# A change to a kernel

A Trainium2 kernel in raw Bass. Each change is traced through the code before it is run; then its result is given, and at the end why.

## The inputs

From the reference program:

~~~python
D_MODEL = 2048
BATCH = 1
SEQ = 256
DEPTH = 1
DEC_BATCH = 8
DEC_SEQ = 8
PAST_LEN = 2048
PAGE_SIZE = 128
MIX_WIDTH = D_MODEL
POOL_WIDTH = MIX_WIDTH // 2
POOL_WINDOWS = (2, 4, 8, 16)
POOL_GROUPS = len(POOL_WINDOWS)
POOL_GROUP_DIM = POOL_WIDTH // POOL_GROUPS
POOL_CACHE = max(POOL_WINDOWS) - 1
HG_WIDTH = MIX_WIDTH - POOL_WIDTH
HG_HEAD_DIM = 128
HG_HEADS = HG_WIDTH // HG_HEAD_DIM
CHUNK = 16
D_FF = ((8 * D_MODEL // 3 + 255) // 256) * 256
IN_COLS = POOL_WIDTH + 4 * HG_WIDTH
EPS = 1e-6
kernel_name = "hybrid_pool_hgrn2_decode_step"
_drawn_inputs = setup_inputs
def setup_inputs(seed: int = 0) -> dict:
    key = jax.random.key(seed)
    ks = jax.random.split(key, 20)
    nrm = lambda k, s, sc: jax.random.normal(k, s, jnp.float32) * sc
    return {
        "x_prompt": nrm(ks[0], (BATCH, SEQ, D_MODEL), 1.0),
        "x_sample": nrm(ks[1], (DEC_BATCH, DEC_SEQ, D_MODEL), 1.0),
        "cache_pool": nrm(ks[2], (DEPTH, DEC_BATCH, POOL_CACHE, POOL_WIDTH), 1.0),
        "state_hgrn": nrm(ks[3], (DEPTH, DEC_BATCH, HG_HEADS, HG_HEAD_DIM, HG_HEAD_DIM), 0.3),
        "lb_param": nrm(ks[4], (DEPTH + 1, HG_WIDTH), 0.1),
        "norm1": 1.0 + nrm(ks[5], (DEPTH, D_MODEL), 0.02),
        "w_in": nrm(ks[6], (DEPTH, D_MODEL, IN_COLS), D_MODEL ** -0.5),
        "w_pool": nrm(ks[7], (DEPTH, POOL_GROUPS, POOL_GROUP_DIM, POOL_GROUP_DIM), POOL_GROUP_DIM ** -0.5),
        "pool_scale": 1.0 + nrm(ks[8], (DEPTH, POOL_WIDTH), 0.02),
        "hg_norm": 1.0 + nrm(ks[9], (DEPTH, HG_WIDTH), 0.02),
        "w_o": nrm(ks[10], (DEPTH, MIX_WIDTH, D_MODEL), MIX_WIDTH ** -0.5),
        "norm2": 1.0 + nrm(ks[11], (DEPTH, D_MODEL), 0.02),
        "w_gate": nrm(ks[12], (DEPTH, D_MODEL, D_FF), D_MODEL ** -0.5),
        "w_up": nrm(ks[13], (DEPTH, D_MODEL, D_FF), D_MODEL ** -0.5),
        "w_down": nrm(ks[14], (DEPTH, D_FF, D_MODEL), D_FF ** -0.5),
        "norm_f": 1.0 + nrm(ks[15], (D_MODEL,), 0.02),
    }
def setup_inputs(seed=0):
    import zlib
    import numpy as np
    out = dict(_drawn_inputs(seed))
    spreads = {}
    factors = {'pool_scale': 5.481, 'hg_norm': 7.692, 'norm2': 4.665, 'norm_f': 2.739}
    for name, (base, spread) in spreads.items():
        noise = np.random.default_rng([zlib.crc32(name.encode()), seed]).standard_normal(out[name].shape)
        drawn = base * np.exp(spread * noise) if base else spread * noise
        out[name] = __import__('jax').numpy.asarray(drawn.astype(out[name].dtype))
    for name, factor in factors.items():
        out[name] = (out[name] * factor).astype(out[name].dtype)
    return out
~~~

## The kernel

This version passes the check below. Parts that the changes do not touch are left out, as marked.

~~~python
from contextlib import ExitStack
import concourse.bass as bass
from concourse import mybir
F32 = mybir.dt.float32
F32R = mybir.dt.float32r
BF16 = mybir.dt.bfloat16
U32 = mybir.dt.uint32
ALU = mybir.AluOpType
ACT = mybir.ActivationFunctionType
MUL, ADD, SUB = ALU.mult, ALU.add, ALU.subtract
P = 128
D = 2048
KD = D // P
HD = D // 2
TP, NB, TS = 256, 8, 8
NS = NB * TS
HB, HS = NB // 2, NS // 2
N = TP + NS
CH = 128
# ... lines 20 to 25 left out
HEADS = 8
# ... lines 27 to 32 left out
PARAMS = (("norm1", KD), ("norm2", KD), ("norm_f", KD), ("lb_param", 2 * HEADS),
          ("pool_scale", PW // P), ("hg_norm", HEADS))
C_ID = 0
C_AI = C_ID + P
C_MP = C_AI + P
C_MS = C_MP + LP * P
# ... lines 39 to 44 left out
QSTEP = 32
# ... lines 46 to 48 left out
def constant_table(np):
# ... lines 50 to 53 left out
    for level in range(LP):
        half, size = 2 ** level, 2 ** (level + 1)
# ... lines 56 to 59 left out
        if level < LS:
            c[:NS, C_MS + level * 32:C_MS + level * 32 + 32] = m[:NS, :32]
    for b in range(HB):
        for copy in range(3):
            c[copy * HS + b * TS:copy * HS + (b + 1) * TS, C_BM + b] = 1
# ... lines 65 to 75 stand in the diff
    wg_v, wu_v, wd_v = by_rows(w_gate[0]), by_rows(w_up[0]), by_rows(w_down[0])
    ctx = ExitStack()
    with ctx:
        def keep(name, shape, dt=F32):
            return ctx.enter_context(nc.sbuf_tensor(name, shape, dt))
# ... lines 81 to 85 left out
        def sem(name):
            return ctx.enter_context(nc.semaphore(name))
        x1 = keep("x_res", [P, KD, N])
        a_hi = keep("a_hi", [P, KD, N], F32R)
        a_lo = keep("a_lo", [P, KD, N], F32R)
        raw = keep("w_raw", [P, 2, KD * P])
        whi = keep("w_hi", [P, 2, KD * P], F32R)
        wlo = keep("w_lo", [P, 2, KD * P], F32R)
# ... lines 94 to 101 stand in the diff
        stat = keep("stat", [P, 12])
        lbt = keep("lb_tmp", [P, 6, HEADS])
        oss = keep("o_square_sums", [P, 3])
        epst = keep("eps_col", [P, 1])
        warm = keep("sqrt_warm", [P, 2])
        h_hi, h_lo = passing([("h_hi", [P, KB, N], F32R), ("h_lo", [P, KB, N], F32R)])
        bp_hi = keep("mp_hi", [P, HEADS, N], F32R)
# ... lines 109 to 113 left out
        xt, = passing([("xt", [P, 3, D], F32)])
# ... lines 115 to 145 left out
        zb, (SA, SB, SC, TV, TK, OT) = bank[:2], bank[2:]
        ident = cst[:, C_ID:C_ID + P]
        def pcol(name, i):
            at = 0
            for n, r in PARAMS:
                if n == name:
                    return par[:, bass.ds(i + at, 1)]
# ... lines 153 to 172 stand in the diff
        pool_mm, mp_hi_s, mp_lo_s, st_tr, st_copied, out_done = (
            sem(n) for n in ("pool_mm", "mp_hi_s", "mp_lo_s", "st_tr", "st_copied", "out_done"))
        zf_tanh, f_ready, prod_ready, q_ready, qr_ready, qm_ready, kx_ready, km_ready = (
            sem(n) for n in ("zf_tanh", "f_ready", "prod_ready", "q_ready", "qr_ready", "qm_ready", "kx_ready",
                             "km_ready"))
        v_tr, k_tr, vt_ready, kt_ready, vm_ready, sc_mm, sc_put, put_go = (
            sem(n) for n in ("v_tr", "k_tr", "vt_ready", "kt_ready", "vm_ready", "sc_mm", "sc_put", "put_go"))
        v3_hi, v3_lo, k3_lo = (sem(n) for n in ("v3_hi", "v3_lo", "k3_lo"))
        st_mm, s1_ready, s2_ready, s2_stored, sdec_ready, sn_mm, sn_ready, sn_stored = (
            sem(n) for n in ("st_mm", "s1_ready", "s2_ready", "s2_stored", "sdec_ready", "sn_mm", "sn_ready", "sn_stored"))
        o_mm, o_squared, o_std, o_rec, o_scaled, o_back = (
            sem(n) for n in ("o_mm", "o_squared", "o_std", "o_rec", "o_scaled", "o_back"))
        g_act, gated, gm_hi, gm_lo, oss_fill, qm_zero = (
            sem(n) for n in ("g_act", "gated", "gm_hi", "gm_lo", "oss_fill", "qm_zero"))
        x1_sq, x1_acc, h2_hi, h2_lo = (sem(n) for n in ("x1_sq", "x1_acc", "h2_hi", "h2_lo"))
        ffn_mean, gate_act, hid_ready, hid_hi, hid_lo = (
            sem(n) for n in ("ffn_mean", "gate_act", "hid_ready", "hid_hi", "hid_lo"))
        x2_scaled, x2_sq, x2_acc, last_sq, y_tr, y_copied, y_rec, y_mean, y_early, y_scaled_a, y_scaled_v = (
            sem(n) for n in ("x2_scaled", "x2_sq", "x2_acc", "last_sq", "y_tr", "y_copied", "y_rec", "y_mean", "y_early", "y_scaled_a",
                             "y_scaled_v"))
        block = ctx.enter_context(nc.Block())
# ... lines 194 to 200 stand in the diff
            return both.rearrange("p (k u c) -> p k u c", u=2, c=P)
        def side_by_side(w, chunk):
            return w[:, :, CHUNKS[chunk][0] * P:CHUNKS[chunk][1] * P].rearrange("p u (k c) -> p k u c", c=P)
        CHUNKS = ((0, 2), (2, 4), (4, 8), (8, 12), (12, 16))
# ... lines 205 to 212 stand in the diff
        def blocks_of(ap, level, n):
            return ap[:, 0:n].rearrange("p (m a j) -> p m a j", a=2, j=2 ** level)
        def times(level, n, lo, t0=0):
            m, m0 = n // 2 ** (level + 1), t0 // 2 ** (level + 1)
# ... lines 217 to 233 left out
        def facing(ap, level, j):
            size = 2 ** (level + 1)
            return bass.AP(ap.tensor, ap.offset + HS * j + 2 ** level,
                           [ap.ap[0], [CH + HS * (CH // HS - 1 - 2 * j), NC], [size, HS // size], [1, 2 ** level]])
        def facing_out(ap, level, j):
            return bass.AP(ap.tensor, ap.offset + HS // 2 * j,
                           [ap.ap[0], [(CH + HS * (CH // HS - 1 - 2 * j)) // 2, NC], [2 ** level, HS // 2 ** (level + 1)],
# ... lines 241 to 265 stand in the diff
                after(sp, lo_ready, 2 * n - 6)
# ... lines 267 to 288 stand in the diff
                for k in range(2):
                    load(2 * i + k, k, win_v, (0, KD), (2 * i + k) * P)
            sp.dma_start(pool_sample[0, :, 0:CACHE - TS, :], cache_pool[0, :, TS:CACHE, :]).then_inc(out_done, 16)
            with sp.Fori(0, HEADS) as h:
                for j, part in enumerate((2, 1, 3, 4)):
                    load(H0 + 4 * h + j, j % 2, win_v, (0, KD), part * PW + h * P)
            with sp.Fori(0, KD // 2) as i:
# ... lines 296 to 304 left out
            for i, (t, cols) in enumerate(Y_DVE):
                sp.wait_ge(y_scaled_v, i + 1)
                if t < 2:
                    sp.dma_start(y_prompt[0, t * P:(t + 1) * P, cols], yt[:, t, cols]).then_inc(out_done, 16)
                else:
                    store_samples(sp, 0)
            sp.wait_ge(s2_stored, 16 * HEADS)
            sp.wait_ge(sn_stored, 16 * HEADS)
            sp.wait_ge(out_done, 16 * (3 + len(Y_DVE) + 1 + len(Y_ACT)))
        @block.tensor
        def _(pe):
            def unit(n, par_, rhs, halves=HALF, between=(None, None), tile_wait=None,
# ... lines 317 to 319 left out
                for p, (k0, k1) in enumerate(halves):
                    pe.wait_ge(hi_ready, 2 * n + p - 3)
                    pe.wait_ge(lo_ready, 2 * n + p - 3)
                    for k in range(k0, k1):
# ... lines 324 to 326 left out
                        cols = slice(k * P, (k + 1) * P)
# ... lines 328 to 343 left out
            def h_rhs(k):
                return h_hi[:, k, :], h_lo[:, k, :]
            def to_all(out_bank, signal):
                pe.matmul(out_bank[:, 0:TP].rearrange("p (c t) -> p c t", c=2)[:, 0, :], ones[:, :], dg[:, 0:P],
# ... lines 348 to 381 stand in the diff
                cols = slice(k * P, (k + 1) * P)
                for chunk in range(5):
                    if k == CHUNKS[chunk][0]:
                        pe.wait_ge(first_hi, chunk + 1)
                        pe.wait_ge(first_lo, chunk + 1)
                for u in range(2):
                    out = zb[u][:, 0:N]
                    pe.matmul(out, whi[:, u, cols], a_hi[:, k, :], start=(k == 0), stop=False)
                    pe.matmul(out, whi[:, u, cols], a_lo[:, k, :], start=False, stop=False)
                    last = pe.matmul(out, wlo[:, u, cols], a_hi[:, k, :], start=False, stop=(k == KD - 1))
                    if u == 0 and k == HALF[0][1] - 1:
# ... lines 393 to 408 stand in the diff
                    cols = slice((2 * g + c) * P, (2 * g + c + 1) * P)
                    last = pe.transpose(OT[:, c * P:c * P + NB * CACHE], cache_t[:, cols],
                                        ident[0:NB * CACHE, 0:NB * CACHE])
                last.then_inc(cache_tr, 1)
# ... lines 413 to 418 left out
            def pool_product(g):
                pe.wait_ge(wp_loaded, 16)
                pe.wait_ge(pooled_ready, g + 1)
                for ct, bk in enumerate((SA, SB)):
                    if g >= 1:
                        pe.wait_ge(mp_lo_s, 2 * (g - 1) + ct + 1)
                    for kc in range(2):
                        last = pe.matmul(bk[:, 0:N], wp[:, g, kc, ct * P:(ct + 1) * P], pooled[:, kc, :],
# ... lines 427 to 433 stand in the diff
                pool_states(0)
            def fourth_end():
                pool_states(1)
                pool_product(0)
# ... lines 438 to 445 stand in the diff
            unit(U0 + 6, 0, a_rhs, between=(sixth_mid, None))
            unit(U0 + 7, 1, a_rhs, between=(None, lambda: pool_product(2)))
            def rec_scores(r, n):
                pe.wait_ge(kx_ready, (LP + 1) * (r + 1))
                after(pe, k3_lo, r)
                pe.transpose(TK[:, 0:P], kp[:, 0:CH], ident)
                pe.transpose(TK[:, P:TP], kp[:, CH:TP], ident)
                pe.transpose(TK[0:NS, TP:TP + P], ks[LS], ident).then_inc(k_tr, 1)
# ... lines 454 to 458 left out
                def level(bk, at, l):
                    for j in range(CH // HS):
                        keys_of = km[l][:, HS * j:HS * (j + 1)]
                        rows = bk[HS * j:HS * (j + 1), at:at + P]
# ... lines 463 to 465 left out
                        else:
                            c, half = (j % 2, 32) if l == 5 else (j // 2, 64)
# ... lines 468 to 485 left out
                for l in range(LS):
                    for i in range(2):
                        t0, at = TP + HS * i, N + 32 * l + HS // 2 * i
# ... lines 489 to 498 left out
                pe.transpose(TV[0:NS, TP:TP + P], vv[:, TP:N], ident).then_inc(v_tr, 1)
            def rec_s0(r):
                pe.wait_ge(s0_loaded, 16 * (r + 1))
                pe.wait_ge(qm_ready, r + 1)
                out = OT[:, TP:TP + P]
                for i in range(2):
                    for j in range(NB // 2):
                        b = 2 * j + i
                        at = QSTEP * b - TS * i
# ... lines 508 to 532 left out
            def rec_back(r):
# ... lines 534 to 536 left out
                pe.transpose(OT[:, TP:TP + P], tm[:, 2, :], ident).then_inc(o_back, 1)
# ... lines 538 to 552 left out
            def part_of(j, k0, k1, used=0):
                for k in range(k0, k1):
# ... lines 555 to 558 left out
                    cols = slice(k * P, (k + 1) * P)
# ... lines 560 to 588 left out
            def rms_second():
                pe.wait_ge(x1_acc, KD)
                pe.matmul(TV[:, 0:N], ones[:, :], acc[:, :], start=True, stop=True).then_inc(stat_mm, 1)
            def ffn(b, first, final):
# ... lines 593 to 603 left out
                def y_tiles(j, par_, half):
                    def go():
                        pe.wait_ge(x2_scaled, j + 1)
                        after(pe, y_copied, j - 1)
                        bk = (SA, SB)[par_]
# ... lines 609 to 632 left out
                if final:
                    def column_means(out_bank, src, signal):
# ... lines 635 to 638 left out
                        last.then_inc(signal, 1)
# ... lines 640 to 652 left out
        def _(act):
            def split_hi(n, par_, halves=HALF):
                act.wait_ge(raw_loaded[par_], 8 * (n - par_) - 16)
                for p, tiles in enumerate(halves):
                    hi_piece(n, par_, p, tiles)
            def hi_piece(n, par_, p, tiles):
                k0, k1 = tiles
# ... lines 660 to 676 stand in the diff
                               accum_out=stat[0:rows, at:at + 1]).then_inc(ss_ready, 1)
            def first_piece(chunk):
# ... lines 679 to 709 stand in the diff
                act.wait_ge(cache_tr, g + 1)
                after(act, pooled_ready, g - 1)
                act.wait_ge(pad_zero, 1)
                for c in range(2):
                    seqs = uu[:, g % 2, c, CACHE + TP:UW].rearrange("p (b t) -> p b t", b=NB)[:, :, 0:CACHE]
                    last = act.activation(seqs, OT[:, c * P:c * P + NB * CACHE].rearrange("p (b t) -> p b t", b=NB),
                                          ACT.Copy)
# ... lines 717 to 728 left out
            def state_copy(g):
                act.wait_ge(st_tr, g + 1)
                act.activation(st_new[:, g * TP:(g + 1) * TP], TK[0:NS + CACHE, 0:TP], ACT.Copy).then_inc(st_copied, 1)
            def pool_hi(g):
                for ct, bk in enumerate((SA, SB)):
                    j = 2 * g + ct
                    act.wait_ge(pool_mm, j + 1)
                    act.activation(bp_hi[:, j, :], bk[:, 0:N], ACT.Copy, scale=pcol("pool_scale", j)).then_inc(mp_hi_s, 1)
# ... lines 737 to 754 left out
            def forget(h, n):
                act.wait_ge(unit_read, n + 1)
                act.activation(zf[:, :], zf[:, :], ACT.Tanh, scale=0.5).then_inc(zf_tanh, 1)
# ... lines 758 to 760 left out
                act.activation(tl[0][:, :, 1:3], zf[:, :].rearrange("p (m a) -> p m a", a=2), ACT.Identity,
                               bias=lbt[:, 3, bass.ds(h, 1)], scale=lbt[:, 5, bass.ds(h, 1)]).then_inc(f_ready, 1)
# ... lines 763 to 775 left out
            def rec_tokens(r):
# ... lines 777 to 779 left out
                sample_rows(k3, TK, (0, 2)).then_inc(kt_ready, 1)
                act.wait_ge(v_tr, r + 1)
                act.activation(vt[:, 0:2, :], TV[:, 0:TP].rearrange("p (c v) -> p c v", c=2), ACT.Copy)
                act.activation(vt[0:NS, 2, :], TV[0:NS, TP:TP + P], ACT.Copy).then_inc(vt_ready, 1)
                sample_rows(v3, TV, (0, 1)).then_inc(v3_hi, 1)
            def rec_squares(r, silu_next=True):
# ... lines 786 to 793 left out
                act.activation(stat[:, 0:3], oss[:, :], ACT.Sqrt, bias=epst[:, 0:1], scale=1.0 / P).then_inc(o_std, 1)
# ... lines 795 to 801 left out
            def decayed(r):
                act.wait_ge(s0_loaded, 16 * (r + 1))
# ... lines 804 to 809 left out
            def load_s0(h):
                act.wait_ge(o_mm, h)
                act.wait_ge(sdec_ready, h)
                act.dma_start(s0[:, :, :], state_hgrn[0, :, bass.ds(h, 1), :, :].rearrange("b o k v -> k (b o) v"))\
                   .then_inc(s0_loaded, 16)
# ... lines 815 to 821 left out
            def gate_split(h):
                act.wait_ge(gated, h + 1)
                act.activation(bh_hi[:, h, :], ga[:, :], ACT.Copy).then_inc(gm_hi, 1)
# ... lines 825 to 882 left out
            def hidden_hi(c, j):
                act.wait_ge(hid_ready, c + 1)
                act.activation(h_hi[:, j, :], hid[:, :], ACT.Copy).then_inc(hid_hi, 1)
            def ffn(b, first, final):
# ... lines 887 to 892 left out
                if first:
                    split_hi(n0 + 1, 1)
                    act.wait_ge(stat_mm, 1)
                    act.activation(sg[:, :], TV[:, 0:N], ACT.Sqrt, bias=epst[:, 0:1], scale=1.0 / D).then_inc(rms_std, 1)
# ... lines 897 to 905 left out
                def y_part(j, par_, half):
# ... lines 907 to 909 left out
                    act.activation(sample_pair(j, half)[:, half * NS:(half + 1) * NS], x2[:, par_, TP:N], ACT.Copy,
                                   scale=pcol("norm_f", j)).then_inc(x2_scaled, 1)
                def y_copy(j, par_, half):
                    act.wait_ge(y_tr, j + 1)
                    bk = (SA, SB)[par_]
# ... lines 915 to 960 left out
            for i, (t, cols) in enumerate(Y_ACT):
                act.activation(yt[:, t, cols], yt[:, t, cols], ACT.Copy, scale=stat[:, 3 + t:4 + t]).then_inc(y_scaled_a, 1)
                act.wait_ge(y_scaled_a, i + 1)
                act.dma_start(y_prompt[0, t * P:(t + 1) * P, cols], yt[:, t, cols]).then_inc(out_done, 16)
# ... lines 965 to 968 left out
        def _(dve):
# ... lines 970 to 977 left out
            def lo_piece(n, par_, p, tiles):
                dve.wait_ge(hi_ready, 2 * n + p - 3)
                cols = slice(tiles[0] * P, tiles[1] * P)
                dve.tensor_tensor(wlo[:, par_, cols], raw[:, par_, cols], whi[:, par_, cols].bitcast(F32), SUB)\
                   .then_inc(lo_ready, 1)
# ... lines 983 to 993 left out
            def split_rest(out_lo, src, out_hi):
                return dve.tensor_tensor(out_lo, src, out_hi.bitcast(F32), SUB)
            dve.memset(ones[:, :], 1.0).then_inc(fill_done, 1)
            dve.memset(meanc[:, 0:1], 1.0 / D)
# ... lines 998 to 1013 stand in the diff
                dve.tensor_tensor(lbt[:, 1, :], rows[:, 0, :], lbt[:, 0, :], SUB)
                dve.tensor_tensor(lbt[:, 2, :], rows[:, 1, :], lbt[:, 0, :], SUB).then_inc(lb_max, 1)
            def lower_bound():
                dve.wait_ge(lb_exp, 1)
# ... lines 1018 to 1020 left out
                dve.tensor_scalar(lbt[:, 5, :], lbt[:, 4, :], -0.5, 0.5, MUL, ADD)
                dve.tensor_scalar(lbt[:, 3, :], lbt[:, 4, :], 0.5, 0.5, MUL, ADD).then_inc(lb_ready, 1)
            def first_piece(chunk):
# ... lines 1024 to 1051 stand in the diff
            def newton(y, mean, tmp):
                def step(ins):
                    newtons[0] = newtons[0] + 1
                    ins.then_inc(newton_step, 1)
# ... lines 1056 to 1059 left out
            def diagonals(src, signal):
# ... lines 1061 to 1063 left out
                dve.tensor_scalar(dg[0:NS, TP:N], ident[0:NS, 0:NS], stat[0:NS, src + 2:src + 3], None, MUL)\
                   .then_inc(signal, 1)
            def rms_row(count):
                dve.wait_ge(rms_bcast, count)
                dve.tensor_copy(rbc[:, :], TK[:, 0:N]).then_inc(rms_ready, 1)
                dve.wait_ge(rms_ready, count)
            dve.wait_ge(rms_std, 1)
            link(dve.tensor_scalar(stat[:, 3:6], stat[:, 6:9], 1.0 / D, EPS, MUL, ADD))
# ... lines 1072 to 1079 stand in the diff
                done(U0 + ft)
                after(dve, pooled_ready, g - 1)
                after(dve, tails_ready, g - 1)
                row = uu[:, g % 2, c, :]
                z = (SC, TV)[c] if g == 1 else zb[c]
# ... lines 1085 to 1110 left out
                    dve.scalar_tensor_tensor(out=bp_lo[:, j, :], in0=bk[:, 0:N], scalar=pcol("pool_scale", j),
                                             in1=bp_hi[:, j, :].bitcast(F32), op0=MUL, op1=SUB).then_inc(mp_lo_s, 1)
# ... lines 1113 to 1119 left out
            dve.wait_ge(masks_loaded, 16)
# ... lines 1121 to 1145 left out
            def queries(h):
# ... lines 1147 to 1151 left out
                for l in range(LP):
                    n = N if l < LS - 1 else TP
                    dve.wait_ge(qr_ready, (LP + 1) * h + l + 1)
                    if l == LS - 1:
                        dve.tensor_tensor(qm[:, :].rearrange("p (b t) -> p b t", t=QSTEP)[:, :, 0:TS]
                                          .rearrange("p b (a j) -> p b a j", a=2),
                                          blocks_of(qr[l][:, TP:N], l, NS), times(l, NS, 0, TP), MUL).then_inc(qm_ready, 1)
# ... lines 1159 to 1163 left out
            def rec_scores(r):
                puts = [PUTS * r]
                def put(out, where, src):
                    after(dve, sc_put, puts[0])
                    dve.sem_inc(put_go, 1)
                    dve.copy_predicated(out, where, src).then_inc(sc_put, 1)
# ... lines 1170 to 1182 left out
                for l in range(LS):
                    at = C_MS + 32 * l
# ... lines 1185 to 1189 left out
            def rec_sample_lo(r):
                for copy, t3, bk, ready, signal in ((2, v3, TV, v3_hi, v3_lo), (1, k3, TK, kt_ready, k3_lo)):
# ... lines 1192 to 1195 left out
                    last.then_inc(signal, 1)
            def rec_state(r):
                dve.wait_ge(st_mm, r + 1)
                after(dve, s2_stored, 16 * r)
                dve.tensor_copy(s1[:, :], SC[:, 0:P]).then_inc(s1_ready, 1)
# ... lines 1201 to 1222 left out
                dve.scalar_tensor_tensor(out=ga[:, 0:TP], in0=prompt, scalar=pcol("hg_norm", r), in1=ga[:, 0:TP],
                                         op0=MUL, op1=MUL)
                own = ga[:, TP:N].rearrange("p (g t) -> p g t", t=2 * TS)
                dve.scalar_tensor_tensor(out=own, in0=samples, scalar=pcol("hg_norm", r), in1=own,
                                         op0=MUL, op1=MUL).then_inc(gated, 1)
# ... lines 1228 to 1287 left out
            def mixed_sum(j, k):
                done(O0 + j)
                dve.tensor_tensor(x1[:, j, :], x1[:, j, :], zb[k][:, 0:N], ADD).then_inc(unit_read, 1)
            def mixed_lo(j):
                dve.wait_ge(h2_hi, j + 1)
                dve.scalar_tensor_tensor(out=a_lo[:, j, :], in0=x1[:, j, :], scalar=pcol("norm2", j),
                                         in1=a_hi[:, j, :].bitcast(F32), op0=MUL, op1=SUB).then_inc(h2_lo, 1)
# ... lines 1295 to 1304 left out
            def ffn(b, first, final):
# ... lines 1306 to 1334 left out
                def down(j, par_):
                    done(nd + j)
                    if final:
                        after(dve, x2_acc, j - 1)
                        after(dve, x2_scaled, j - 1)
                        dve.tensor_tensor(x2[:, par_, :], x1[:, j, :], zb[par_][:, 0:N], ADD).then_inc(unit_read, 1)
                    else:
                        dve.tensor_tensor(x1[:, j, :], x1[:, j, :], zb[par_][:, 0:N], ADD).then_inc(unit_read, 1)
# ... lines 1343 to 1364 left out
            dve.tensor_scalar(stat[:, 9:12], TV[:, 0:3], EPS, None, ADD).then_inc(y_rec, 1)
# ... lines 1366 to 1372 left out
            newton(stat[:, 3:6], stat[:, 6:9], stat[:, 9:12])
            dve.wait_ge(y_copied, KD)
            for t, cols in Y_DVE:
                dve.tensor_scalar(yt[:, t, cols], yt[:, t, cols], stat[:, 3 + t:4 + t], None, MUL)\
# ... lines 1377 to 1388 stand in the diff
            steps = 0
            for g, w in enumerate(WINDOWS):
                pool.wait_ge(unit_read, U0 + 2 * g + 2)
                pool.wait_ge(cache_in, g + 1)
                after(pool, pooled_ready, g)
                src, dst, spare, first = uu[:, g % 2], wa, wb, 1
                span = 1
                while span < w:
# ... lines 1397 to 1405 left out
                    src, dst, spare, first = dst, spare, dst, first + span
# ... lines 1407 to 1414 left out
            def keys(h):
# ... lines 1416 to 1424 left out
                for l in range(LP):
                    src, m = (kp if l else kx0), CH // 2 ** (l + 1)
                    one = ones[:, 0:1].unsqueeze(2).unsqueeze(3).to_broadcast([P, NC, m, 2 ** l])
                    pool.wait_ge(kx_ready, (LP + 1) * h + l + 1)
                    pool.tensor_tensor(km[l][:, :].rearrange("p (m a j) -> p a m j", a=2, j=2 ** l),
                                       left_halves(src[:, :], l), one, MUL).then_inc(km_ready, 1)
# ... lines 1431 to 1445 left out
            pool.wait_ge(fill_done, 3)
            pool.wait_ge(masks_loaded, 16)
# ... lines 1448 to 1455 left out
            with pool.Fori(0, KD) as j:
                pool.wait_ge(unit_read, O0 + j + 1)
                pool.tensor_tensor(sq[:, :], x1[:, j, :], x1[:, j, :], MUL).then_inc(x1_sq, 1)
# ... lines 1459 to 1469 left out
                pool.tensor_tensor(acc[:, :], acc[:, :], sq[:, :], ADD).then_inc(x2_acc, 1)
                pool.wait_ge(x2_acc, j + 1)
            with pool.Fori(0, KD // 2 - 1) as i:
# ... lines 1473 to 1480 stand in the diff
    import concourse.bacc as bacc
    from concourse.bass_utils import run_bass_kernel_spmd as run
# ... lines 1483 to 1488 stand in the diff
    r = run(nc, [arrays], core_ids=[0])
    return tuple(r.results[0][f"out_{i}"] for i in range(len(OUTS)))
~~~

## The check

Each version is built for the chip and then run in the instruction-level simulator with its race detector on. The run must end, and the outputs must be finite and agree with the reference within bounds. A version can fail by a data race, a semaphore race, a deadlock, NaN or inf, wrong values, a read of memory that it has not written, or a refusal by the build. The simulator fills memory that was never written with NaN and refuses most reads of bytes that still belong to an earlier tile.

## Change 1, to the kernel above

~~~diff
--- before.py
+++ after.py
@@ -65,11 +65,9 @@
     for g, w in enumerate(WINDOWS):
         c[:, C_IC + 16 * g:C_IC + 16 * g + 16] = 1 / np.minimum(np.arange(16) + 1, w).astype(np.float32)
     return c
-def hybrid_kernel(nc, x_prompt, x_sample, cache_pool, state_hgrn, lb_param, norm1, w_in, w_pool, pool_scale,
-                  hg_norm, w_o, norm2, w_gate, w_up, w_down, norm_f, consts,
+def hybrid_kernel(nc, x_prompt, x_sample, cache_pool, state_hgrn, w_in, w_pool, w_o, w_gate, w_up, w_down,
+                  consts, x_turned, w_first_two, params,
                   y_prompt, y_sample, pool_prompt, hgrn_prompt, pool_sample, hgrn_sample):
-    param_of = {"norm1": norm1, "norm2": norm2, "norm_f": norm_f, "lb_param": lb_param,
-                "pool_scale": pool_scale, "hg_norm": hg_norm}
     def by_rows(w):
         return w.rearrange("(k p) c -> p k c", p=P)
     win_v, wo_v = by_rows(w_in[0]), by_rows(w_o[0])
@@ -94,8 +92,6 @@
         cst = keep("cst", [P, C_END])
         n_par = sum(r for _, r in PARAMS)
         par = keep("par", [P, n_par])
-        v_rep = keep("v_rep", [P, 6 * HS])
-        prow = v_rep[0:n_par, 0:P]
         ones = keep("ones_mat", [P, P])
         meanc = keep("mean_cols", [P, 2])
         rbc = keep("rms_bc", [P, N])
@@ -153,20 +149,20 @@
                 at += r
         raw_loaded = [sem("raw_loaded0"), sem("raw_loaded1")]
         hi_ready, lo_ready, piece_used, unit_read = (sem(n) for n in ("hi_ready", "lo_ready", "piece_used", "unit_read"))
-        ident_loaded, masks_loaded, norm1_loaded, par_loaded, wp_loaded, cache_loaded, s0_loaded = (
-            sem(n) for n in ("ident_loaded", "masks_loaded", "norm1_loaded", "par_loaded", "wp_loaded",
+        ident_loaded, masks_loaded, par_loaded, wp_loaded, cache_loaded, s0_loaded = (
+            sem(n) for n in ("ident_loaded", "masks_loaded", "par_loaded", "wp_loaded",
                              "cache_loaded", "s0_loaded"))
-        x_loaded = [[sem(f"x_loaded{chunk}{i}") for i in range(3)] for chunk in range(5)]
+        x_loaded = [sem(f"x_loaded{chunk}") for chunk in range(5)]
+        xt_loaded = [[sem(f"xt_loaded{half}{i}") for i in range(3)] for half in range(2)]
         w_first = [sem(f"w_first{chunk}") for chunk in range(5)]
-        first_hi, first_lo, w2_loaded, w3_loaded, x_pad = (
-            sem(n) for n in ("first_hi", "first_lo", "w2_loaded", "w3_loaded", "x_pad"))
-        fill_done, par_t, par_ready, lb_max, lb_exp, lb_ready = (
-            sem(n) for n in ("fill_done", "par_t", "par_ready", "lb_max", "lb_exp", "lb_ready"))
+        first_hi, first_lo, w2_loaded, w3_loaded = (
+            sem(n) for n in ("first_hi", "first_lo", "w2_loaded", "w3_loaded"))
+        fill_done, lb_max, lb_exp, lb_ready = (
+            sem(n) for n in ("fill_done", "lb_max", "lb_exp", "lb_ready"))
         dve_link, newton_step = sem("dve_link"), sem("newton_step")
         ss_ready, rms_std, rms_diag, rms_bcast, rms_ready, stat_mm = (
             sem(n) for n in ("ss_ready", "rms_std", "rms_diag", "rms_bcast", "rms_ready", "stat_mm"))
-        xt_t, xres_act, xres_dve, ahi_ready, alo_ready = (
-            sem(n) for n in ("xt_t", "xres_act", "xres_dve", "ahi_ready", "alo_ready"))
+        ahi_ready, alo_ready = (sem(n) for n in ("ahi_ready", "alo_ready"))
         t_ones, tails_ready, sc_zero, acc_zero, pad_zero, cache_tr, cache_in, win_step, win_ready, fix_ready, pooled_ready = (
             sem(n) for n in ("t_ones", "tails_ready", "sc_zero", "acc_zero", "pad_zero", "cache_tr", "cache_in", "win_step", "win_ready", "fix_ready",
                              "pooled_ready"))
@@ -194,7 +190,6 @@
         def after(eng, semaphore, value):
             if not isinstance(value, int) or value > 0:
                 eng.wait_ge(semaphore, value)
-        AHEAD = 3
         HALF = ((0, 8), (8, 16))
         def first_raw(chunk):
             both = raw[:, :, :].rearrange("p s x -> p (s x)")[:, 2 * CHUNKS[chunk][0] * P:2 * CHUNKS[chunk][1] * P]
@@ -205,8 +200,6 @@
         def sample_pair(j, half):
             return yt[:, 2, bass.ds(HD + P * j - half * HD, P)]
         BEHIND = (1, 3, 7, 11)
-        X_ACT = tuple(range(2, KD, 2))
-        X_DVE = (0,) + tuple(range(1, KD, 2))
         HALF_D = ((0, 8), (8, KB))
         Y_DVE = ((0, slice(0, 512)), (0, slice(512, 1024)), (2, slice(0, HD)), (1, slice(0, 1024)))
         Y_ACT = ((0, slice(1024, D)), (1, slice(1024, D)))
@@ -241,25 +234,22 @@
                             [1, 2 ** level]])
         def right_half(ap, level):
             return ap.rearrange("p (m a j) -> p m a j", a=2, j=2 ** level)[:, :, 1, :]
-        def load_params(eng, some, signal):
-            at = 0
-            for name, rows in PARAMS:
-                if (name, rows) in some:
-                    src = param_of[name]
-                    src = src.rearrange("(r p) -> r p", p=P) if name == "norm_f" else src.rearrange("l (r p) -> (l r) p", p=P)
-                    eng.dma_start(prow[at:at + rows, :], src).then_inc(signal, 16)
-                at += rows
-        def load_x(eng, chunk, i):
-            cols = slice(CHUNKS[chunk][0] * P, CHUNKS[chunk][1] * P)
-            rows, src = (P, x_prompt[0, i * P:(i + 1) * P, cols]) if i < 2 else (NS, x_sample.rearrange("b t d -> (b t) d")[:, cols])
-            eng.dma_start(xt[0:rows, i, cols], src).then_inc(x_loaded[chunk][i], 16)
+        def load_x(eng, chunk):
+            k0, k1 = CHUNKS[chunk]
+            eng.dma_start(x1[:, k0:k1, :], x_turned[:, k0:k1, :]).then_inc(x_loaded[chunk], 16)
+        def load_tokens(eng, half):
+            cols = slice(half * HD, (half + 1) * HD)
+            for i in range(2):
+                eng.dma_start(xt[:, i, cols], x_prompt[0, i * P:(i + 1) * P, cols]).then_inc(xt_loaded[half][i], 16)
+            eng.dma_start(xt[0:NS, 2, cols], x_sample.rearrange("b t d -> (b t) d")[:, cols])\
+               .then_inc(xt_loaded[half][2], 16)
         def store_samples(eng, half):
             eng.dma_start(y_sample.rearrange("b t d -> (b t) d")[:, half * HD:(half + 1) * HD],
                           yt[half * NS:(half + 1) * NS, 2, 0:HD]).then_inc(out_done, 16)
         def first_weights(eng, chunk):
             k0, k1 = CHUNKS[chunk]
             eng.dma_start(raw[:, :, :].rearrange("p s x -> p (s x)").rearrange("p (k c) -> p k c", c=2 * P)[:, k0:k1, :],
-                          win_v[:, k0:k1, 0:2 * P]).then_inc(w_first[chunk], 16)
+                          w_first_two[:, k0:k1, :]).then_inc(w_first[chunk], 16)
         @block.sync
         def _(sp):
             def load(n, par_, view, tiles, col):
@@ -267,22 +257,18 @@
                 k0, nk = tiles
                 sp.dma_start(raw[:, par_, 0:nk * P].rearrange("p (k c) -> p k c", c=P),
                              view[:, bass.ds(k0, nk), bass.ds(col, P)]).then_inc(raw_loaded[par_], 16)
+            for chunk in range(5):
+                first_weights(sp, chunk)
+                if chunk >= 2:
+                    load_x(sp, chunk)
             sp.dma_start(cst[:, C_ID:C_ID + P], consts[:, C_ID:C_ID + P]).then_inc(ident_loaded, 16)
-            for chunk in range(5):
-                if chunk >= 2:
-                    first_weights(sp, chunk)
-                load_x(sp, chunk, 0)
-                if chunk >= 2:
-                    load_x(sp, chunk, 1)
-                    load_x(sp, chunk, 2)
-                else:
-                    first_weights(sp, chunk)
-            load_params(sp, PARAMS[1:], par_loaded)
             sp.wait_ge(first_lo, 3)
             sp.dma_start(raw[:, 0, :].rearrange("p (k c) -> p k c", c=P), win_v[:, :, 2 * P:3 * P]).then_inc(w2_loaded, 16)
             sp.dma_start(cache_t[:, :], cache_pool[0].rearrange("b t c -> (b t) c")).then_inc(cache_loaded, 16)
+            load_tokens(sp, 0)
             sp.wait_ge(first_lo, 5)
             sp.dma_start(raw[:, 1, :].rearrange("p (k c) -> p k c", c=P), win_v[:, :, 3 * P:4 * P]).then_inc(w3_loaded, 16)
+            load_tokens(sp, 1)
             sp.dma_start(cst[:, C_AI:C_END], consts[:, C_AI:C_END]).then_inc(masks_loaded, 16)
             sp.dma_start(wp[:, :, :, :], w_pool[0].rearrange("g (k p) d -> p g k d", p=P)).then_inc(wp_loaded, 16)
             with sp.Fori(2, (H0 // 2)) as i:
@@ -348,34 +334,12 @@
                           start=True, stop=True)
                 pe.matmul(out_bank[:, P:TP], ones[:, :], dg[:, P:TP], start=True, stop=True)
                 pe.matmul(out_bank[:, TP:N], ones[0:NS, :], dg[0:NS, TP:N], start=True, stop=True).then_inc(signal, 1)
-            def x_transposes(k):
-                for chunk in range(5):
-                    if k == CHUNKS[chunk][0]:
-                        for i in range(3):
-                            pe.wait_ge(x_loaded[chunk][i], 16)
-                b4 = (SA, SB, SC, TV)[k % 4]
-                if k >= 4:
-                    if k - 4 in X_DVE:
-                        pe.wait_ge(xres_dve, X_DVE.index(k - 4) + 1)
-                    else:
-                        pe.wait_ge(xres_act, X_ACT.index(k - 4) + 1)
-                for i in range(2):
-                    pe.transpose(b4[:, i * P:(i + 1) * P], xt[:, i, k * P:(k + 1) * P], ident)
-                pe.transpose(b4[:, TP:TP + P], xt[:, 2, k * P:(k + 1) * P], ident).then_inc(xt_t, 1)
             def keep_busy(count):
                 for _ in range(count):
                     pe.matmul(OT[:, :].rearrange("p (a b) -> p a b", b=P), ones[:, :],
                               ones[:, :].unsqueeze(1).to_broadcast([P, 4, P]), start=True, stop=True)
             pe.wait_ge(fill_done, 1)
-            keep_busy(2)
-            pe.wait_ge(ident_loaded, 16)
-            pe.wait_ge(norm1_loaded, 16)
-            pe.transpose(TK[:, 0:KD], prow[0:KD, :], ident[0:KD, 0:KD]).then_inc(par_t, 1)
-            keep_busy(1)
-            pe.wait_ge(fill_done, 3)
-            pe.wait_ge(x_pad, 1)
-            for k in range(2):
-                x_transposes(k)
+            keep_busy(5)
             for k in range(KD):
                 pe.wait_ge(ahi_ready, k + 1)
                 pe.wait_ge(alo_ready, k + 1)
@@ -393,16 +357,12 @@
                         last.then_inc(piece_used, 1)
                     if k == KD - 1:
                         last.then_inc(piece_used, 1 + u)
-                for ahead in ((2, 3) if k == 0 else (k + AHEAD,)):
-                    if ahead < KD:
-                        x_transposes(ahead)
-            pe.wait_ge(par_loaded, 16 * (len(PARAMS) - 1))
-            pe.transpose(TK[:, P:P + n_par], prow, ident[0:n_par, 0:n_par]).then_inc(par_t, 1)
             def rms_first():
                 pe.wait_ge(fill_done, 3)
                 pe.wait_ge(rms_diag, 1)
                 to_all(TK, rms_bcast)
             def cache_tiles(g):
+                pe.wait_ge(ident_loaded, 16)
                 pe.wait_ge(cache_loaded, 16)
                 after(pe, cache_in, g)
                 for c in range(2):
@@ -427,7 +387,7 @@
                                          start=(kc == 0), stop=(kc == 1))
                     last.then_inc(pool_mm, 1)
             def spread_rms(k):
-                if k == 6:
+                if k == 12:
                     rms_first()
             def fourth_mid():
                 cache_tiles(2)
@@ -438,8 +398,8 @@
             def sixth_mid():
                 cache_tiles(3)
                 pool_states(2)
+            pe.wait_ge(fill_done, 3)
             unit(U0 + 2, 0, a_rhs, between=(lambda: cache_tiles(0), None), own_bank=SC, read=0)
-            pe.wait_ge(xres_dve, len(X_DVE))
             unit(U0 + 3, 1, a_rhs, between=(None, lambda: cache_tiles(1)), after_tile=spread_rms, own_bank=TV, read=0)
             unit(U0 + 4, 0, a_rhs, between=(fourth_mid, fourth_end), read=1)
             unit(U0 + 5, 1, a_rhs, between=(None, lambda: pool_product(1)), read=2)
@@ -660,17 +620,15 @@
                 after(act, piece_used, 2 * n + p - 3)
                 act.activation(whi[:, par_, k0 * P:k1 * P], raw[:, par_, k0 * P:k1 * P], ACT.Copy)\
                    .then_inc(hi_ready, 1)
-            load_params(act, PARAMS[:1], norm1_loaded)
+            act.dma_start(par[:, :], params[:, :]).then_inc(par_loaded, 16)
             for chunk in range(2):
-                load_x(act, chunk, 1)
-                load_x(act, chunk, 2)
+                load_x(act, chunk)
             act.wait_ge(fill_done, 3)
             act.activation(warm[:, 0:1], epst[:, 0:1], ACT.Sqrt)
             squares = [0]
             def square(half, i):
                 rows, at = (P if i < 2 else NS), 2 * i + half
-                for chunk in ((0, 1, 2), (3, 4))[half]:
-                    act.wait_ge(x_loaded[chunk][i], 16)
+                act.wait_ge(xt_loaded[half][i], 16)
                 after(act, ss_ready, squares[0])
                 squares[0] += 1
                 act.activation(junk[0:rows, :], xt[0:rows, i, half * HD:(half + 1) * HD], ACT.Square,
@@ -679,31 +637,27 @@
                 act.wait_ge(w_first[chunk], 16)
                 act.activation(side_by_side(whi, chunk), first_raw(chunk), ACT.Copy).then_inc(first_hi, 1)
             first_piece(0)
-            act.wait_ge(par_ready, 1)
+            act.wait_ge(par_loaded, 16)
             for k in range(KD):
-                act.wait_ge(xt_t, k + 1)
-                bk = (SA, SB, SC, TV)[k % 4]
-                act.activation(a_hi[:, k, :], bk[:, 0:N], ACT.Copy, scale=pcol("norm1", k)).then_inc(ahi_ready, 1)
-                if k in X_ACT:
-                    act.activation(x1[:, k, :], bk[:, 0:N], ACT.Copy).then_inc(xres_act, 1)
+                for chunk in range(5):
+                    if k == CHUNKS[chunk][0]:
+                        act.wait_ge(x_loaded[chunk], 16)
+                act.activation(a_hi[:, k, :], x1[:, k, :], ACT.Copy, scale=pcol("norm1", k)).then_inc(ahi_ready, 1)
                 if k in BEHIND:
                     first_piece(BEHIND.index(k) + 1)
-                if k == 8:
-                    square(0, 0)
-                if k == 13:
-                    act.wait_ge(w2_loaded, 16)
-                    hi_piece(2, 0, 0, HALF[0])
-            square(0, 1)
+            act.wait_ge(w2_loaded, 16)
+            hi_piece(2, 0, 0, HALF[0])
             hi_piece(2, 0, 1, HALF[1])
-            square(0, 2)
-            square(1, 0)
+            for i in range(3):
+                square(0, i)
             act.wait_ge(w3_loaded, 16)
             hi_piece(3, 1, 0, HALF[0])
+            square(1, 0)
+            hi_piece(3, 1, 1, HALF[1])
             square(1, 1)
             square(1, 2)
             act.wait_ge(ss_ready, 7)
             act.activation(stat[:, 9:12], stat[:, 6:9], ACT.Sqrt, bias=epst[:, 0:1], scale=1.0 / D).then_inc(rms_std, 1)
-            hi_piece(3, 1, 1, HALF[1])
             act.wait_ge(lb_max, 1)
             act.activation(lbt[:, 1:3, :], lbt[:, 1:3, :], ACT.Exp).then_inc(lb_exp, 1)
             def cache_copy(g):
@@ -998,16 +952,11 @@
             dve.memset(meanc[:, 1:2], 1.0 / P)
             dve.memset(oss[:, :], 1.0)
             dve.memset(epst[:, :], EPS).then_inc(fill_done, 1)
-            dve.memset(SA[:, 3 * P:4 * P], 0.0)
-            dve.memset(SB[:, 3 * P:4 * P], 0.0)
+            for bk in (SA, SB, SC):
+                dve.memset(bk[:, 2 * P:4 * P], 0.0)
             dve.memset(stat[:, :], 0.5).then_inc(fill_done, 1)
-            dve.wait_ge(par_t, 1)
-            dve.tensor_copy(par[:, 0:KD], TK[:, 0:KD]).then_inc(par_ready, 1)
-            dve.wait_ge(par_ready, 1)
+            dve.wait_ge(par_loaded, 16)
             def lower_bound_max():
-                dve.wait_ge(par_t, 2)
-                dve.tensor_copy(par[:, KD:n_par], TK[:, P + KD:P + n_par]).then_inc(par_ready, 1)
-                dve.wait_ge(par_ready, 2)
                 lb0 = 3 * KD
                 rows = par[:, lb0:lb0 + 2 * HEADS].rearrange("p (r h) -> p r h", r=2)
                 link(dve.tensor_tensor(lbt[:, 0, :], rows[:, 0, :], rows[:, 1, :], ALU.max))
@@ -1024,28 +973,18 @@
                 dve.wait_ge(first_hi, chunk + 1)
                 dve.tensor_tensor(side_by_side(wlo, chunk), first_raw(chunk),
                                   side_by_side(whi, chunk).bitcast(F32), SUB).then_inc(first_lo, 1)
-            def residual(k):
-                dve.tensor_copy(x1[:, k, :], (SA, SB, SC, TV)[k % 4][:, 0:N]).then_inc(xres_dve, 1)
             first_piece(0)
             for k in range(KD):
-                bk = (SA, SB, SC, TV)[k % 4]
                 dve.wait_ge(ahi_ready, k + 1)
-                src = bk[:, 0:N]
-                if k in X_ACT:
-                    dve.wait_ge(xres_act, X_ACT.index(k) + 1)
-                    src = x1[:, k, :]
-                dve.scalar_tensor_tensor(out=a_lo[:, k, :], in0=src, scalar=pcol("norm1", k),
+                dve.scalar_tensor_tensor(out=a_lo[:, k, :], in0=x1[:, k, :], scalar=pcol("norm1", k),
                                          in1=a_hi[:, k, :].bitcast(F32), op0=MUL, op1=SUB).then_inc(alo_ready, 1)
-                if k in X_DVE[:-2]:
-                    residual(k)
                 if k in BEHIND:
                     first_piece(BEHIND.index(k) + 1)
             lo_piece(2, 0, 0, HALF[0])
-            for k in X_DVE[-2:]:
-                residual(k)
             lower_bound_max()
             lo_piece(2, 0, 1, HALF[1])
             lo_piece(3, 1, 0, HALF[0])
+            lo_piece(3, 1, 1, HALF[1])
             dve.wait_ge(ss_ready, 6)
             ss = stat[:, 0:6].rearrange("p (i h) -> p i h", h=2)
             dve.tensor_tensor(stat[:, 6:9], ss[:, :, 0], ss[:, :, 1], ADD).then_inc(ss_ready, 1)
@@ -1072,8 +1011,8 @@
             link(dve.reciprocal(stat[:, 6:9], stat[:, 9:12]))
             newtons = [0]
             newton(stat[:, 6:9], stat[:, 3:6], stat[:, 0:3])
+            dve.wait_ge(ident_loaded, 16)
             diagonals(6, rms_diag)
-            lo_piece(3, 1, 1, HALF[1])
             dve.wait_ge(pad_zero, 1)
             def u_part(ft):
                 g, c = ft // 2, ft % 2
@@ -1377,12 +1316,10 @@
                    .then_inc(y_scaled_v, 1)
         @block.gpsimd
         def _(pool):
-            pool.memset(xt[NS:P, 2, :], 0.0).then_inc(x_pad, 1)
             pool.wait_ge(ss_ready, 6)
             for q in range(2):
                 last = pool.memset(uu[:, q, :, 0:CACHE], 0.0)
             last.then_inc(pad_zero, 1)
-            pool.wait_ge(xt_t, KD)
             for l in range(LP + 1):
                 last = pool.memset(tl[l][:, :, :], 1.0)
             last.then_inc(t_ones, 1)
@@ -1473,8 +1410,7 @@
                 for k in range(2):
                     x2_squares(2 * i + k, k)
             x2_squares(KD - 2, 0)
-INS = ["x_prompt", "x_sample", "cache_pool", "state_hgrn", "lb_param", "norm1", "w_in", "w_pool", "pool_scale",
-       "hg_norm", "w_o", "norm2", "w_gate", "w_up", "w_down", "norm_f"]
+INS = ["x_prompt", "x_sample", "cache_pool", "state_hgrn", "w_in", "w_pool", "w_o", "w_gate", "w_up", "w_down"]
 OUTS = [(1, TP, D), (NB, TS, D), (1, 1, CACHE, PW), (1, 1, HEADS, P, P), (1, NB, CACHE, PW), (1, NB, HEADS, P, P)]
 def kernel(**inputs):
     import numpy as np
@@ -1483,6 +1419,12 @@
     nc = bacc.Bacc("TRN2", target_bir_lowering=False, num_devices=1)
     arrays = {f"in_{name}": np.ascontiguousarray(inputs[name]) for name in INS}
     arrays["in_consts"] = constant_table(np)
+    tokens = np.concatenate([inputs["x_prompt"].reshape(TP, D), inputs["x_sample"].reshape(NS, D)])
+    arrays["in_x_turned"] = np.ascontiguousarray(tokens.T.reshape(KD, P, N).transpose(1, 0, 2))
+    first_two = inputs["w_in"][0][:, 0:2 * P].reshape(KD, P, 2 * P)
+    arrays["in_w_first_two"] = np.ascontiguousarray(first_two.transpose(1, 0, 2))
+    arrays["in_params"] = np.ascontiguousarray(
+        np.concatenate([inputs[name].reshape(rows, P) for name, rows in PARAMS]).T)
     args = [nc.dram_tensor(n, a.shape, mybir.dt.from_np(a.dtype), kind="ExternalInput").ap() for n, a in arrays.items()]
     args += [nc.dram_tensor(f"out_{i}", s, F32, kind="ExternalOutput").ap() for i, s in enumerate(OUTS)]
     hybrid_kernel(nc, *args)
~~~

### Trace

1. The hunks, in order.
 - Signature: six parameter tensors go; `x_turned`, `w_first_two`, `params` arrive.
 - `v_rep`/`prow` leave SBUF.
 - Semaphores: `x_loaded` becomes five, `xt_loaded` is 2×3; `norm1_loaded`, `x_pad`, `par_t`, `par_ready`, `xt_t`, `xres_*` go.
 - `AHEAD`, `X_ACT`, `X_DVE` go.
 - `load_x` now writes `x1`; `load_tokens` writes `xt`; `first_weights` has a new source.
 - SP order changes; tokens load after `first_lo` 3 and 5.
 - PE: x and parameter transposes go; `ident_loaded` moves to `cache_tiles`; `rms_first` moves from k=6 to k=12; a `fill_done` 3 wait precedes unit 2.
 - ACT: loads `par`, makes `a_hi` from `x1`, reorders squares and pieces.
 - DVE: PSUM memsets widen, residual copies go, `lo_piece(3,1,1)` moves up, an `ident_loaded` wait is added.
 - Pool: the `xt` pad memset and the `xt_t` wait go.
 - Host: three arrays are built.

2. Host layouts. `tokens.T` is [2048, 320]; `.reshape(KD, P, N).transpose(1, 0, 2)` gives [128, 16, 320], with element (p, k, t) equal to x[t, 128k+p]. That is what `x1[:, k, :]` held: prompt columns 0–255, then samples b·8+t. `w_first_two` element (p, k, c) is w_in[128k+p, c], the same as `win_v[:, k, 0:256]`. `params` concatenates to [80, 128] (16+16+16+16+8+8) and transposes to [128, 80]; `lb_param` reshapes in the old "(l r)" order. The dictionary order is ten INS, then consts, x_turned, w_first_two, params, which matches the signature. No mismatch.

3. Does every reader of `par` come after its DMA? ACT has `act.wait_ge(par_loaded, 16)` before the k loop, and DVE waits the same before `lower_bound_max` and the k loop. One DMA feeds this semaphore, so 16 means landed. Printed `pcol` uses are all on these two engines, after these waits.

4. `x1` as DMA destination. ACT waits `x_loaded[chunk]` at k = 0, 2, 4, 8, 12, each fed by one DMA: ACT issues chunks 0 and 1, SP issues 2, 3 and 4. DVE reads `x1[:, k, :]` after `ahi_ready` k+1, which ACT raises after its own wait. For k=0 that is chunk 0, for k=9 chunk 3, for k=15 chunk 4. Later writers such as `mixed_sum` are on DVE itself, after its `done` wait, which follows PE's `alo_ready` waits. Closed by the `ahi_ready` chain.

5. First matmuls. PE at k waits `ahi_ready` and `alo_ready` k+1, and at chunk starts `first_hi`/`first_lo`. BEHIND = (1, 3, 7, 11) puts chunks 1..4 one k before their need at 2, 4, 8, 12, on both engines. Neither ACT nor DVE waits on PE within its k loop now, so there is no cycle there.

6. Split pieces for units 2 and 3. The waits are 2n+p−3: 1, 2, 3, 4. PE raises `piece_used` by 1 at (k=7, u=0), 1 at (k=15, u=0) and 2 at (k=15, u=1), giving 1, 2, 4. ACT order is now (2,0), (2,1), (3,0), (3,1); DVE order is the same, so `hi_ready` and `lo_ready` name the same pieces. The raw slot 0 reload waits `first_lo` 3: chunks 0..2 occupy flat columns 0–2047, exactly slot 0. Slot 1 waits 5. The next loads wait `lo_ready` 2 for n=4 and 4 for n=5, both correct.

7. Can `xt` and the squares deadlock or race? Half 0 loads follow `first_lo` 3, half 1 follows 5; both are reached without squares. `square(half, i)` waits `xt_loaded[half][i]`, one DMA each, rows 0–63 for i=2, so the removed zero rows are never read there. Columns `2*i+half` cover 0..5 once each in the new order. `ss_ready` reaches 6, DVE adds 7, ACT waits 7.

8. Overlays: `xt` comes from `passing`, so could a neighbour in that space be written sooner? Pool's first memset still follows `ss_ready` 6, after all six reads; the `tl` memsets come after it on the same engine. PE no longer reads `xt`, so dropping the `xt_t` wait leaves no reader uncovered. The printed DMAs between (`cst`, `wp`, `cache_t`, and `raw` for units 2 and 3) were already issued before the squares ended. The allocation in `passing` is left out.

9. PSUM contents. The transposes used to write columns 0–383 of SA, SB, SC and TV. Now `bk[:, 2 * P:4 * P]` zeroes 256–511 of SA, SB and SC, before `fill_done` 3. PE waits 3 before unit 2, which writes SC 0–319, so memset and matmul are ordered. `keep_busy` meanwhile writes OT only, a different bank, so no bank collision under the Trainium skill's PSUM page. SA and SB 0–319 are written by `pool_product`.

10. TV has no memset. Unit 3 writes columns 0–319; later transposes write 0–255 fully and rows 0–63 of 256–383. Printed reads are `TV[:, 0:N]`, `TV[:, 0:TP]`, `TV[0:NS, TP:TP + P]`, `TV[:, 0:3]`. Rows 64–127 of 320–383 appear in none. The `sample_rows` body is left out, but it also serves TK, which never had x transposes there.

11. RMS chain. In unit 3, k=12 lies in half 1, needing `lo_ready` 4. DVE issues `lo_piece(3,1,1)` before its `ss_ready` wait, and ACT's `hi_piece(3,1,1)` precedes `square(1,1)`, needing only `piece_used` 4. Then `rms_std`, Newton, `diagonals`, `rms_diag`; none waits for unit 3. `ident_loaded` comes from an SP DMA with no wait ahead of it. No cycle.

12. `ident` readers: PE waits in `cache_tiles(0)`, inside unit 2 and ahead of the printed transposes; DVE waits before `diagonals`. Both are covered.

13. Removed names. No printed remaining line uses `par_ready`, `xt_t`, `x_pad`, `X_DVE`, `prow` or `v_rep`. `v_rep` was [128, 192], wider than `prow` needs; a use in a left-out line cannot be excluded, but none is printed.

14. Forecast: the riskiest access is the later load of `xt` into shared space, closed by Pool's `ss_ready` 6 wait behind all six `xt_loaded` waits; next is TV's unfilled corner, with no printed reader. No fault is found, so a pass is expected.

Verdict before the run: it passes the check (chance of passing: 83 in 100).

### Result

The version passed the check. It also gave the right result on a Trainium2 chip.

## Why change 1 passed

A near version read memory that it had not written, or went out of bounds:

~~~text
RuntimeError: Attempt to read data for psum tensor bank2 (id: 3) accessed memory that's partially uninitialized
~~~

From that version to this one:

~~~diff
--- before.py
+++ after.py
@@ -953,7 +953,6 @@
             dve.memset(oss[:, :], 1.0)
             dve.memset(epst[:, :], EPS).then_inc(fill_done, 1)
-            dve.memset(SA[:, 3 * P:4 * P], 0.0)
-            dve.memset(SB[:, 3 * P:4 * P], 0.0)
-            dve.memset(SC[:, 2 * P:3 * P], 0.0)
+            for bk in (SA, SB, SC):
+                dve.memset(bk[:, 2 * P:4 * P], 0.0)
             dve.memset(stat[:, :], 0.5).then_inc(fill_done, 1)
             dve.wait_ge(par_loaded, 16)
~~~

The change removes the x transposes. The removed code wrote `b4[:, i * P:(i + 1) * P]` and `b4[:, TP:TP + P]`, so columns 0–383 of SA, SB, SC and TV were once filled on all 128 partitions. Without them, any later read of a part that no instruction wrote fails in the simulator.

The deciding line is `dve.memset(bk[:, 2 * P:4 * P], 0.0)` over SA, SB and SC. It covers columns 256–511, and `.then_inc(fill_done, 1)` on the `stat` memset behind it, with PE's added `pe.wait_ge(fill_done, 3)`, puts it ahead of unit 2, which writes SC.

The near version zeroed only 384–511 of SA and SB and 256–383 of SC. It left 256–383 of SA and SB to later writers and did not zero 384–511 of SC. Its run stopped with "psum tensor bank2 (id: 3) accessed memory that's partially uninitialized". By `bank[2:]`, bank2 is likely SA, which makes the missing part lie in columns 320–383: `pool_product` writes only up to column 319. The reading instruction is not named, and the score code is partly left out. In the passing kernel before the change, the x transposes protected those columns. The rule is the message's: a read of partly unwritten PSUM is refused.

The trace in hindsight. The forecast was right. Step 9 holds the deciding fact: the widened memset, ordered before unit 2 by `fill_done` 3. It did not name a reader that needs columns 256–383. Step 14 ranks `xt` in shared space as "the riskiest access"; the near run shows the riskier place was the PSUM columns that the x transposes used to fill, closed in step 9. No count in the trace is false. Steps 8, 10 and 13 rested on left-out lines: `passing`, `sample_rows`, and uses of `v_rep`. The pass settles these doubts for the simulator, and the chip run gave the right result as well.

To carry over. When a change removes writes that also filled a PSUM bank, list the columns and partitions they covered and find, for each, the write that now precedes its first read.
